# A change to a kernel

A Trainium2 kernel in raw Bass. Each change is traced through the code before it is run; then its result is given, and at the end why.

## The inputs

From the reference program:

~~~python
D_MODEL = 2048
BATCH = 1
SEQ = 256
DEPTH = 2
CHUNK = 64
N_MIXERS = 2
Q_BLOCK = 128
MLA_HEADS = 16
QK_NOPE = 128
QK_ROPE = 64
V_HEAD = 128
Q_LORA = 512
KV_LORA = 512
ROPE_THETA = 10000.0
MLA_QK = QK_NOPE + QK_ROPE
MLA_WIDTH = MLA_HEADS * V_HEAD
MLA_IN = Q_LORA + KV_LORA + QK_ROPE + MLA_WIDTH
ML_HEADS = 8
ML_QK = 128
ML_V = 256
ML_QK_WIDTH = ML_HEADS * ML_QK
ML_WIDTH = ML_HEADS * ML_V
CONV_W = 4
ML_IN = 2 * ML_QK_WIDTH + 2 * ML_WIDTH + 2 * ML_HEADS + ML_WIDTH
ALPHA = (2 * DEPTH) ** 0.25
BETA = (8 * DEPTH) ** -0.25
EPS = 1e-6
DEPTH_2 = 1
HEAD_DIM = 128
N_HEADS_A = D_MODEL // 256
N_KV_A = max(1, N_HEADS_A // 4)
N_HEADS_B = D_MODEL // 256
GRID_W = 64
NA_ROWS = 8
NA_COLS = 16
ROPE_AXIS_DIM = HEAD_DIM // 2
D_FF = -(-(8 * D_MODEL) // (3 * 256)) * 256
NORM_EPS = 1e-6
D_IN = sum(IN_SPLITS)
_drawn_inputs = setup_inputs
def setup_inputs(seed=0):
    out = dict(first_inputs(seed))
    for name, value in second_inputs(seed + 1).items():
        if name != "x":
            out[name + "_2"] = value
    return out
def setup_inputs(seed=0):
    import zlib
    import numpy as np
    out = dict(_drawn_inputs(seed))
    spreads = {}
    factors = {'mla_q_norm': 8.0,
     'mla_kv_norm': 8.0,
     'ml_conv_b': 8.0,
     'ml_head_norm': 8.0,
     'b_ada_2': 3.21,
     'norm1_w_2': 8.0,
     'q_norm_w_2': 8.0,
     'k_norm_w_2': 8.0,
     'nat_rpb_2': 8.0,
     'norm2_w_2': 3.644}
    for name, (base, spread) in spreads.items():
        noise = np.random.default_rng([zlib.crc32(name.encode()), seed]).standard_normal(out[name].shape)
        drawn = base * np.exp(spread * noise) if base else spread * noise
        out[name] = __import__('jax').numpy.asarray(drawn.astype(out[name].dtype))
    for name, factor in factors.items():
        out[name] = (out[name] * factor).astype(out[name].dtype)
    return out
~~~

## The kernel

This version passes the check below. Parts that the changes do not touch are left out, as marked.

~~~python
from contextlib import ExitStack
import concourse.bass as bass
from concourse import mybir
import numpy as np
ALU = mybir.AluOpType
ACT = mybir.ActivationFunctionType
AX_X = mybir.AxisListType.X
F32 = mybir.dt.float32
F32R = mybir.dt.float32r
I32 = mybir.dt.int32
P = 128
SEQ = 256
TOK = SEQ // P
D = 2048
KD = D // P
COLS = 1024
HALF = 512
RING = 4
# ... lines 19 to 23 left out
ML_H, ML_QK, ML_V = 8, 128, 256
ML_SCALE = float(ML_QK) ** -0.5
TAPS = 4
N_A, N_KV, HD = 8, 2, 128
GRID_W, NA_COLS, REL_R, REL_C = 64, 16, 6, 31
# ... lines 29 to 33 left out
for _name, _n in (("q_norm", 4), ("kv_norm", 4), ("ln_w0", 16), ("ln_b0", 16), ("head_norm", 16), ("conv_w", 64),
                  ("conv_b", 16), ("norm1", 16), ("norm2", 16), ("c", 16)):
# ... lines 36 to 38 left out
for _name, _n in (("ident", 128), ("inv_freq", 32), ("causal", 256), ("window", 64), ("toeplitz", 191),
                  ("cos", 128), ("sin", 128), ("select", 1024)):
# ... lines 41 to 49 left out
B_CONV = B_MO + 32
B_VOZ = B_CONV + 32
B_LO = B_VOZ + 96
# ... lines 53 to 55 left out
B_KB = B_QB + 16
B_VB = B_KB + 16
B_MERGE = B_VB + 16
B_WO = B_MERGE + 96
B_FFN = B_WO + 32
B_DOWN = B_FFN + 16 * FFN_PASSES
# ... lines 62 to 69 stand in the diff
GROUP = {}
LAST_IN_GROUP = {}
FREED = {}
SPLIT_BASE = {}
_total = {"act": 0, "dve": 0, "split": 0, "taps": 0, "product": 0}
_group, _last = 1, {0: None, 1: None}
for _entry in TURN_PLAN:
    _name, _who = _entry.split(":")
    _name, _, _at = _name.partition("@")
# ... lines 79 to 82 left out
    SPLIT_BASE[_name] = _total[_kind]
    _total[_kind] += int(_who[len(_kind):] or 1)
    FREED[_name] = (_kind, _total[_kind])
LAST_BLOCK = {"c": B_Z, "z0": B_Z + 16, "z1": B_QN, "qn0": B_QN + 4, "qn1": B_QR, "qr": B_KN, "kn0": B_KN + 4,
              "kn1": B_V, "v0": B_V + 4, "v1": B_MO, "mo0": B_MO + 16, "mo1": B_CONV, "mlq": B_CONV + 16,
              "mlk": B_VOZ, "lo0": B_LO + 16, "lo1": B_QA, "qa": B_KVA, "kva": B_QB, "qb": B_KB, "kb": B_VB,
              "vb": B_MERGE, "wo0": B_WO + 16, "wo1": B_FFN, "down0": B_DOWN + KF, "down1": B_DOWN + 2 * KF}
for _n, _name in enumerate(("mv0", "mv1", "mo_0", "mo_1", "mz0", "mz1")):
    LAST_BLOCK[_name] = B_VOZ + 16 * (_n + 1)
for _name, _end in (("ga0", 16), ("ga1", 32), ("gb0", 48), ("gb1", 64), ("oa0", 72), ("ob0", 80), ("oa1", 88),
                    ("ob1", 96)):
# ... lines 94 to 107 stand in the diff
for _name, _n in ADA_BESIDE.items():
    ADA_FIRST[_name] = sum(ADA_BESIDE[_m] for _m in ADA_FIRST)
N_UNITS = sum(ADA_BESIDE.values()) // KD
def two_block_kernel(nc, positions, x, xT, pack, const, gate_b, qk_norm, rpbT, mla_w_in, mla_w_qb, mla_w_kvb,
                     mla_w_out, ml_w_in, ml_w_out, ln_w, ln_b, w_ada, b_ada, w_in, w_oa, w_ob, w_out, w_gate, w_up,
                     w_down, final_w, out):
    K = 1024
    BASE = 16512
    with ExitStack() as ctx:
        def at(name, kb, shape, dt=F32):
            return nc.alloc_sbuf_tensor_at(name, shape, dt, offset=BASE + int(kb * K))
        def sem(name):
            return ctx.enter_context(nc.semaphore(name))
        raw = at("raw", 0, [P, RING, COLS])
        hi = at("hi", 16, [P, RING, COLS], F32R)
        lo = at("lo", 32, [P, RING, COLS], F32R)
        XH = at("XH", 48, [P, KD, SEQ], F32R)
        XL = at("XL", 64, [P, KD, SEQ], F32R)
# ... lines 126 to 152 left out
        qkT = at("qkT", 144, [P, ML_H, 2, SEQ])
        h_tok = at("h_tok", 144, [P, ML_H, TOK, ML_V])
        mv = at("mv", 160, [P, TOK, ML_H, ML_V + 1])
        conv_tmp = at("conv_tmp", 177, [P, 8, SEQ])
        oz = at("oz", 176.5, [P, TOK, D])
        z_tmp = at("z_tmp", 136, [P, TOK, COLS])
        decay = at("decay", 192.5, [P, 2, 384])
        select = at("select", 195.5, [8, ML_H, P])
# ... lines 161 to 186 left out
        ident = at("ident", 204, [P, P])
# ... lines 188 to 192 left out
        st = at("st", 206.25, [P, TOK, 4, 6])
        mvar = at("mvar", 206.4375, [P, TOK, 2])
        ss = at("ss", 206.46875, [P, 32])
        ra = at("ra", 206.59375, [P, 32])
        ry = at("ry", 206.71875, [P, 32])
# ... lines 198 to 215 left out
        gi = at("gi", 129, [8, SEQ])
        gf = at("gf", 130, [8, SEQ])
        ge = at("ge", 131, [8, SEQ])
        gF = at("gF", 132, [8, SEQ])
        gM = at("gM", 133, [8, SEQ])
        causal = at("causal", 134, [P, SEQ])
        G_col = at("G_col", 135, [P, TOK, ML_H])
        E_col = at("E_col", 135.0625, [P, TOK, ML_H])
        dens = at("dens", 135.125, [P, 16])
        dinv = at("dinv", 135.1875, [P, 16])
# ... lines 226 to 234 left out
        ps = ctx.enter_context(nc.psum_tensor("ps", [P, 8 * HALF], F32))
        w_landed = [sem(f"w_landed{i}") for i in range(RING)]
        hi_ready, lo_ready = sem("hi_ready"), sem("lo_ready")
        block_done = sem("block_done")
        tiles_turned = sem("tiles_turned")
        turn_done = sem("turn_done")
        tile_split = sem("tile_split")
        taps_done = sem("taps_done")
        product_done = sem("product_done")
        freed_sem = {"act": sem("act_freed"), "dve": sem("dve_freed"), "split": tile_split, "taps": taps_done,
                     "product": product_done}
        ada_landed = [sem(f"ada_landed{i}") for i in range(RING)]
        ada_used = sem("ada_used")
        acc_zero = sem("acc_zero")
        bias_landed = [sem(f"bias_landed{i}") for i in range(4)]
        s_dve, s_act = sem("s_dve"), sem("s_act")
        events = {}
        def ev(name):
            if name not in events:
                events[name] = sem("e_" + name)
            return events[name]
        def att_sems(tag):
# ... lines 257 to 264 stand in the diff
        def complete(name):
            if name in BANKS_BEFORE:
                return tiles_turned, BANKS_BEFORE[name] + 4
            return (block_done, LAST_BLOCK[name]) if name in LAST_BLOCK else (turn_done, TURN_COUNT[name])
        def grp(name):
            return GROUP[name] * 4 * HALF
        def T(name, tok, w=COLS):
# ... lines 272 to 282 left out
        flat = "p a b -> p (a b)"
        block = ctx.enter_context(nc.Block())
        @block.sync
        def _(sp):
            def rows(w, k):
                return w[bass.ds(k * P, P), :] if not isinstance(k, int) else w[k * P:(k + 1) * P, :]
            def stream(n0, nb, source):
                first = 0
                if n0 == 0:
                    for j in range(RING):
                        dst, src = source(j, j)
                        sp.dma_start(dst, src).then_inc(w_landed[j], 16)
                    first = 1
                with sp.Fori(first, nb // RING) as g:
                    for j in range(RING):
                        dst, src = source(RING * g + j, j)
                        sp.wait_ge(lo_ready, n0 + RING * g + j - RING + 1)
                        sp.dma_start(dst, src).then_inc(w_landed[j], 16)
            def plain(w, c0):
                return lambda k, j: (raw[:, j, :], rows(w, k)[:, c0:c0 + COLS])
            def head_cols(w, per, h0, nh, off, width):
                def source(k, j):
                    src = rows(w, k).rearrange("p (h e) -> p h e", e=per)[:, h0:h0 + nh, off:off + width]
# ... lines 306 to 332 left out
            def two_rows(k, j):
                src = pairs[k] if isinstance(k, int) else pairs[bass.ds(k, 1), :, :, :].rearrange("b p a n -> (b p) a n")
# ... lines 335 to 362 left out
        def _(pool):
# ... lines 364 to 370 left out
            def ada_units(u0, u1):
# ... lines 372 to 378 left out
                if u0 == 0:
# ... lines 380 to 382 left out
                    u0 = 1
# ... lines 384 to 386 left out
            def init_acc(i, acc, b0, n, zeroed):
                nc.gpsimd.memset(acc, 0.0).then_inc(acc_zero, 1)
                pool.wait_ge(acc_zero, zeroed)
                pool.dma_start(acc[0:1, :], b_ada[0:1, b0:b0 + n]).then_inc(bias_landed[i], 16)
# ... lines 391 to 406 left out
            for half in range(2):
                load("small2", small_raw[:, :, 32 * half:32 * half + 8],
                     ml_w_in[0][:, 6144 + 8 * half:6152 + 8 * half].rearrange("(k p) n -> p k n", p=P))
            init_acc(1, acc_g[:, :], 2 * D, D, 2)
            ada_units(5, 7)
            pool.wait_ge(*complete("gates"))
            for half in range(2):
                load("gate_bias", gate_bias[32 * half:32 * half + 8, :], gate_b[8 * half:8 * half + 8, :])
# ... lines 415 to 421 stand in the diff
            load("tables2", sin2[:, :, :].rearrange(flat), cst("sin"))
            load("tables2", qkn[:, 0, :], qk_norm[0:1, :].partition_broadcast(P))
            load("tables2", qkn[:, 1, :], qk_norm[1:2, :].partition_broadcast(P))
            load("toep", toep[:, :], cst("toeplitz"))
            load("window", window[:, :], cst("window"))
            nc.gpsimd.memset(rel[:, :, :], 0.0).then_inc(ev("rel_zero"), 1)
# ... lines 428 to 431 left out
            pool.wait_ge(*complete("ada1"))
            init_acc(2, acc_s[:, :, :].rearrange(flat), 3 * D, 2 * D, 3)
            pool.wait_ge(*complete("g1"))
# ... lines 435 to 439 left out
        def _(act):
            own = [0]
            def link(ins):
                own[0] += 1
                ins.then_inc(s_act, 1)
                act.wait_ge(s_act, own[0])
            def hi_block(n, j, count):
# ... lines 447 to 449 left out
                nc.scalar.copy(hi[:, j, :], raw[:, j, :]).then_inc(hi_ready, 1)
            def first4(n0):
                for j in range(RING):
                    hi_block(n0 + j, j, landed(n0 + j, j))
            def rest(n0, nb):
                c0 = landed(n0, 0)
# ... lines 456 to 463 stand in the diff
                return grp(name)
            def bank_turned(name, n):
                act.wait_ge(tiles_turned, BANKS_BEFORE[name] + n + 1)
            def each_tok(name, dst, func=None, scale=1.0, width=COLS, src=lambda ap: ap):
                turn(name)
                for tok in range(TOK):
                    if func is not None:
                        ins = nc.scalar.activation(dst(tok), src(T(name, tok, width)), func)
                    elif scale != 1.0:
                        ins = nc.scalar.mul(dst(tok), src(T(name, tok, width)), scale)
                    else:
                        ins = nc.scalar.copy(dst(tok), src(T(name, tok, width)))
                ins.then_inc(freed_sem["act"], 1)
            def whole(name, dst, scale=1.0, width=4 * HALF):
                g = turn(name)
                src = ps[:, g:g + width]
                (nc.scalar.mul(dst, src, scale) if scale != 1.0 else nc.scalar.copy(dst, src)) \
                    .then_inc(freed_sem["act"], 1)
            def operand_full(names, event, gain, shift):
                for n, name in enumerate(names):
                    g = grp(name)
                    for k in range(8):
                        kk = 8 * n + k
                        if k % 2 == 0:
                            bank_turned(name, k // 2)
                        if kk >= 4 and kk % 2 == 0:
                            act.wait_ge(tile_split, SPLIT_BASE[names[0]] + kk // 2 - 1)
# ... lines 491 to 495 left out
            def half_squares(q, event, scratch):
                for tok in range(TOK):
                    act.wait_ge(ev(event), 2 * q + tok + 1)
                    nc.scalar.activation(scratch(tok, q), X[:, tok, q * COLS:(q + 1) * COLS], ACT.Square,
                                         accum_out=ss[:, 2 * q + tok:2 * q + tok + 1]).then_inc(ev("x_squares"), 1)
            def rms_tile(n, squares):
                act.wait_ge(ev("x_squares"), squares)
                act.wait_ge(ev("rms"), n)
                nc.scalar.mul(h_norm[:, 1, :], X[:, 1, :], ry[:, 1:2]).then_inc(ev("h_normed"), 1)
# ... lines 505 to 584 left out
            for q, name in enumerate(("mlq", "mlk")):
# ... lines 586 to 592 left out
                for k in range(8):
                    act.wait_ge(taps_done, 8 * q + k + 1)
                    nc.scalar.activation(qkT[:, k, q, :], conv_tmp[:, k, :], ACT.Silu).then_inc(ev("qk"), 1)
# ... lines 596 to 601 left out
            def v_out(name, q):
                each_tok(name, lambda t: mv[:, t, 4 * q:4 * q + 4, 0:ML_V],
                         src=lambda ap: ap.rearrange("p (h e) -> p h e", e=ML_V))
# ... lines 605 to 607 left out
            nc.scalar.activation(ge[:, :], ge[:, :], ACT.Ln, bias=1.0).then_inc(ev("log1p"), 1)
            rest(B_VOZ + 16, 16)
            act.wait_ge(ev("stabiliser"), 1)
            nc.scalar.activation(gF[:, :], gF[:, :], ACT.Exp, scale=-1.0).then_inc(ev("exp_m"), 1)
            first4(B_VOZ + 32)
            v_out("mv1", 1)
            rest(B_VOZ + 32, 16)
            first4(B_VOZ + 48)
            each_tok("mo_0", lambda t: oz[:, t, 0:COLS], ACT.Sigmoid)
# ... lines 617 to 635 stand in the diff
                        if u >= 4:
# ... lines 637 to 649 stand in the diff
            act.wait_ge(ev("rel"), 64)
            nc.scalar.copy(rel_parts[:, :, :], rel[:, :, :]).then_inc(ev("rel_hi"), 1)
            rest(B_LO + 16, 16)
            first4(B_QA)
            for name, kc0, kc1 in (("biasa", 0, 40), ("biasb", 40, GRID_W)):
                g = turn(name)
# ... lines 656 to 660 left out
                ins.then_inc(freed_sem["act"], 1)
# ... lines 662 to 667 left out
            act.wait_ge(freed_sem["dve"], FREED["ada1"][1])
# ... lines 669 to 689 left out
            for n, (name, sig) in enumerate((("ga0", sig_a), ("ga1", sig_a), ("gb0", sig_b), ("gb1", sig_b))):
                first4(B_MERGE + 16 * (n + 1))
                c0 = n % 2 * COLS
# ... lines 693 to 698 left out
            for name in ("mTa", "mTb"):
                g = grp(name)
                for k in range(4):
                    k0 = (8 if name == "mTb" else 0) + 2 * k
# ... lines 703 to 754 left out
            for tok in range(TOK):
                nc.scalar.mul(X[:, tok, 0:COLS], X[:, tok, 0:COLS], ry[:, tok:tok + 1]).then_inc(ev("result0"), 1)
        @block.vector
        def _(dve):
            own = [0]
            def mark(ins):
                own[0] += 1
                ins.then_inc(s_dve, 1)
                return own[0]
            def after(n):
                dve.wait_ge(s_dve, n)
            def link(ins):
                after(mark(ins))
# ... lines 768 to 771 left out
            def ada_block(u, k):
# ... lines 773 to 779 left out
                nc.vector.scalar_tensor_tensor(out=acc, in0=ada_raw[:, m % RING, :], scalar=c_act[:, k:k + 1], in1=acc,
                                               op0=ALU.mult, op1=ALU.add).then_inc(ada_used, 1)
            def first4(n0):
                for j in range(RING):
                    lo_block(n0 + j, j)
            def rest(n0, nb, name=None, hooks=()):
                if name not in ADA_BESIDE and not hooks:
                    with dve.Fori(1, nb // RING) as g:
                        for j in range(RING):
# ... lines 789 to 799 stand in the diff
                        hooks[done]()
            def turn(name):
                dve.wait_ge(*complete(name))
                return grp(name)
            def free(ins):
                ins.then_inc(freed_sem["dve"], 1)
            rms_done = [0]
            def rsqrt(n, scale, src, event=None):
                a, y, t = ra[:, 0:n], ry[:, 0:n], rt[:, 0:n]
                link(nc.vector.tensor_scalar(a, src, scale, EPS, ALU.mult, ALU.add))
                link(nc.vector.tensor_scalar(t.bitcast(I32), a.bitcast(I32), 1, None, ALU.logical_shift_right))
                link(nc.vector.tensor_scalar(y.bitcast(I32), t.bitcast(I32), -1.0, 1597463007.0, ALU.mult, ALU.add))
                for _i in range(3):
                    link(nc.vector.scalar_tensor_tensor(out=t, in0=y, scalar=-0.5, in1=y, op0=ALU.mult, op1=ALU.mult))
                    link(nc.vector.tensor_tensor(t, t, a, ALU.mult))
                    ins = nc.vector.scalar_tensor_tensor(out=y, in0=t, scalar=1.5, in1=y, op0=ALU.add, op1=ALU.mult)
                    if event is not None and _i == 2:
                        rms_done[0] += 1
                        ins.then_inc(event, 1)
                        dve.wait_ge(event, rms_done[0])
                    else:
                        link(ins)
# ... lines 822 to 828 left out
            def residual(name, q):
# ... lines 830 to 837 left out
                for tok in range(TOK):
                    if tok == 0:
                        after(n_first)
                    else:
                        dve.wait_ge(freed_sem["dve"], FREED[name][1])
# ... lines 843 to 850 left out
            def split_operand(first, event):
                for k in range(0, KD, 2):
                    src = tmp[:, (k % 4) * SEQ:(k % 4 + 2) * SEQ]
# ... lines 854 to 1009 left out
            for q, name in enumerate(("mlq", "mlk")):
                first4((B_CONV + 16, B_VOZ)[q])
                g = turn(name)
                n0 = own[0]
                for s in range(1, TAPS):
                    for k in range(8):
# ... lines 1016 to 1024 left out
                        ins.then_inc(taps_done, 1) if s == TAPS - 1 else mark(ins)
# ... lines 1026 to 1039 left out
            dve.wait_ge(freed_sem["dve"], FREED["gates"][1])
            link(nc.vector.tensor_scalar(ge[:, :], gf[:, :], -1.0, None, ALU.mult))
            nc.vector.tensor_tensor(ge[:, :], ge[:, :], gf[:, :], ALU.min).then_inc(ev("neg_abs"), 1)
# ... lines 1043 to 1047 left out
            link(nc.vector.tensor_tensor(gi[:, :], gi[:, :], gF[:, :], ALU.subtract))
            link(nc.vector.tensor_tensor_scan(gM[:, :], gi[:, :], gi[:, :], 0.0, ALU.max, ALU.max))
            mark(nc.vector.tensor_scalar(ge[:, :], gM[:, :], -1.0, None, ALU.mult))
            nc.vector.tensor_tensor(gF[:, :], gF[:, :], gM[:, :], ALU.add).then_inc(ev("stabiliser"), 1)
            rest(B_VOZ + 16, 16, "mv1")
            first4(B_VOZ + 32)
            rest(B_VOZ + 32, 16, "mo_0")
# ... lines 1055 to 1062 stand in the diff
                    o = oz[:, tok, q * COLS:(q + 1) * COLS]
                    ins = nc.vector.tensor_tensor(o, o, z_tmp[:, tok, :], ALU.mult)
# ... lines 1065 to 1130 stand in the diff
            first4(B_QA)
            dve.wait_ge(ev("rel_hi"), 1)
            nc.vector.tensor_tensor(rel_parts[64:, :, :], rel[64:, :, :], rel_parts[64:, :, :].bitcast(F32),
                                    ALU.subtract).then_inc(ev("rel_parts"), 1)
            residual("lo1", 1)
            mean_and_rstd()
# ... lines 1137 to 1149 left out
            def rms_rows(n_squares, src):
                dve.wait_ge(ev("x_squares"), n_squares)
                if src is None:
                    src = ss[:, 4:6]
# ... lines 1154 to 1164 left out
            def norm_heads(x, heads, which):
                sq = tmp[:, 0:heads * HD].rearrange("p (h e) -> p h e", e=HD)
# ... lines 1167 to 1308 left out
            def ffn_out(p, parity):
# ... lines 1310 to 1315 left out
                nc.vector.tensor_tensor(FL[sl], tmp[:, :].rearrange("p (k t) -> p k t", k=4), FH[sl].bitcast(F32),
                                        ALU.subtract).then_inc(ev("ffn_lo"), 1)
# ... lines 1318 to 1331 left out
            dve.wait_ge(freed_sem["act"], FREED["g2"][1])
# ... lines 1333 to 1348 left out
        def _(pe):
            mm = nc.tensor.matmul
            def start(name):
                if LAST_IN_GROUP[name] is not None:
                    kind, n = FREED[LAST_IN_GROUP[name]]
                    pe.wait_ge(freed_sem[kind], n)
# ... lines 1355 to 1361 stand in the diff
                    j = b % RING
                    pe.wait_ge(lo_ready, n0 + b + 1)
                    for sub in range(per_block):
                        k = b * per_block + sub
                        if need is not None:
                            pe.wait_ge(*need(k))
                        for tok in range(TOK):
                            xh, xl = (m[:, k, tok * P:(tok + 1) * P] for m in (H, L))
                            for x, w, first in ((xh, hi, k == 0), (xh, lo, False), (xl, hi, False)):
                                for c in range(COLS // per_block // HALF):
                                    o = g + (2 * tok + c) * HALF
                                    c0 = (sub + c) * HALF
# ... lines 1374 to 1379 stand in the diff
                        o = g + m * SEQ
                        ins = mm(ps[:, o:o + SEQ], w[:, j, m * P:(m + 1) * P], x(k),
                                 start=first and lead and m % 2 == 0, stop=last and w is lo, skip_group_check=True)
                ins.then_inc(block_done, 1)
            def feature_major(name, n0, nb, H, L, need=None, per=1):
                g = start(name)
                for j in range(RING):
                    pe.wait_ge(lo_ready, n0 + j + 1)
                    if need is not None:
                        pe.wait_ge(need[0], need[1] + j // per + 1)
                    feature_block(g, j, j, lambda k: H[:, k, :], lambda k: L[:, k, :], j == 0,
                                  nb == RING and j == RING - 1)
                if nb > RING:
                    with pe.Fori(1, nb // RING) as gg:
                        for j in range(RING):
                            pe.wait_ge(lo_ready, RING * gg + (n0 + j + 1))
                            if need is not None:
                                pe.wait_ge(need[0], RING // per * gg + (need[1] + j // per + 1))
# ... lines 1398 to 1407 left out
            def transposes(name, tiles):
                g = start(name)
                for n, (o, src) in enumerate(tiles):
                    ins = nc.tensor.transpose(ps[0:src.shape[1], g + o:g + o + P], src, ident[:, :])
                    if name in BANKS_BEFORE and n % 4 == 3:
                        ins.then_inc(tiles_turned, 1)
                if name not in BANKS_BEFORE:
                    done(ins)
            def operand_tiles(src, k0):
                return [(k * SEQ + tok * P, src[:, tok, (k0 + k) * P:(k0 + k + 1) * P])
                        for k in range(8) for tok in range(TOK)]
            def attention(S, units, pr, prT, yt, keys, operands, values):
                for i in range(units + 6):
                    if i < units:
# ... lines 1422 to 1427 left out
                        for n, (q, kk) in enumerate(ops):
                            ins = mm(ps[:, b:b + nk], q, kk, start=(n == 0), stop=(n == len(ops) - 1),
                                     skip_group_check=True)
# ... lines 1431 to 1466 left out
            pe.wait_ge(ev("ident"), 16)
            pe.wait_ge(freed_sem["act"], FREED["kr"][1])
# ... lines 1469 to 1473 left out
            transposes("cT", operand_tiles(c_tok, 0))
# ... lines 1475 to 1487 left out
            pe.wait_ge(freed_sem["act"], FREED["krT"][1])
# ... lines 1489 to 1495 left out
            token_major("mo0", B_MO, 16, XH, XL, lambda k: (A1["lo"], k + 1))
            token_major("mo1", B_MO + 16, 16, XH, XL)
            pe.wait_ge(ev("normed"), 2)
            transposes("x1Ta", operand_tiles(X, 0))
            transposes("x1Tb", operand_tiles(X, 8))
            feature_major("mlq", B_CONV, 16, XH, XL, (tile_split, SPLIT_BASE["x1Ta"]), 2)
# ... lines 1502 to 1559 stand in the diff
                pe.wait_ge(ada_used, 16 * units)
                for vec in range(2):
                    for k in range(KD):
                        o = g + 16 * vec + k
                        ins = mm(ps[:, o:o + 1], acc_s[:, vec, k * P:(k + 1) * P], ones[:, 0:1], start=True, stop=True,
                                 skip_group_check=True)
                done(ins)
# ... lines 1567 to 1575 left out
            for name, kc0, kc1 in (("biasa", 0, 40), ("biasb", 40, GRID_W)):
                g = start(name)
                for kc in range(kc0, kc1):
                    o = g + (kc - kc0) // 10 * HALF + (kc - kc0) % 10 * N_A * REL_R
                    c0 = GRID_W - 1 - kc
# ... lines 1581 to 1586 left out
            transposes("hTa", operand_tiles(h_norm, 0))
            transposes("hTb", operand_tiles(h_norm, 8))
            token_major("qa", B_QA, 16, XH, XL, lambda k: (tile_split, SPLIT_BASE["hTa"] + k // 2 + 1))
# ... lines 1590 to 1596 left out
            pe.wait_ge(freed_sem["act"], FREED["kaT"][1])
# ... lines 1598 to 1613 left out
            transposes("mTa", operand_tiles(merged, 0))
            m_tiles = lambda k: (tile_split, SPLIT_BASE["mTa"] + k // 2 + 1)
            token_major("wo0", B_WO, 16, XH, XL, m_tiles, blocks=(0, 5))
            pe.wait_ge(ev("merged"), 4)
            transposes("mTb", operand_tiles(merged, 8))
# ... lines 1619 to 1622 left out
            transposes("h2Ta", operand_tiles(h_norm, 0))
# ... lines 1624 to 1666 left out
    for half in range(2):
# ... lines 1668 to 1671 left out
    tok = np.arange(SEQ)
# ... lines 1673 to 1713 left out
~~~

## The check

Each version is built for the chip and then run in the instruction-level simulator with its race detector on. The run must end, and the outputs must be finite and agree with the reference within bounds. A version can fail by a data race, a semaphore race, a deadlock, NaN or inf, wrong values, a read of memory that it has not written, or a refusal by the build. The simulator fills memory that was never written with NaN and refuses most reads of bytes that still belong to an earlier tile.

## Change 1, to the kernel above

~~~diff
--- before.py
+++ after.py
@@ -62,8 +62,8 @@
 N_BLOCKS = B_DOWN + 2 * KF
 TURN_PLAN = (
     "c:dve z0:act kr:act krt@0:act z1@1:act cT:split8 qn0:act qn1:act qr:act kn0:dve kn1:dve v0:act v1:act qrT:act krT:act "
-    "mo0:dve mo1:dve x1Ta:split4 x1Tb:split4 mlq:taps8 mlk:taps8 mv0:act gates:dve mv1:act mo_0:act mo_1:act "
-    "mz0:act mz1:act lo0@0:dve lo1:dve biasa:act biasb:act ada1:dve g1:act hTa:split4 hTb:split4 qa:act kva:act qb:act kb:act vb:act "
+    "mo0:dve mo1:dve x1Ta@1:split4 x1Tb:split4 mlq:taps8 mlk:taps8 mv0:act gates:dve mv1:act mo_0:act mo_1:act "
+    "mz0:act mz1@0:act yTa:split8 lo0:dve yTb:split8 lo1@1:dve biasa:act biasb:act ada1:dve g1:act hTa:split4 hTb:split4 qa:act kva:act qb:act kb:act vb:act "
     "qaT:act kaT:act ga0:act ga1:act gb0:act gb1:act oa0:dve ob0:dve oa1:dve ob1:dve "
     "mTa:split4 wo0:dve mTb:split4 wo1@1:dve ada2:dve h2Ta:split4 h2Tb:split4").split() \
     + [f"ffn{i}:product1" for i in range(FFN_PASSES)] + ["g2:act", "down0:dve", "down1:dve"]
@@ -94,14 +94,14 @@
     LAST_BLOCK[_name] = B_MERGE + _end
 for _p in range(FFN_PASSES):
     LAST_BLOCK[f"ffn{_p}"] = B_FFN + 16 * (_p + 1)
-BANKS_BEFORE = {_name: 4 * _n for _n, _name in enumerate(("cT", "x1Ta", "x1Tb", "hTa", "hTb", "mTa", "mTb", "h2Ta",
+BANKS_BEFORE = {_name: 4 * _n for _n, _name in enumerate(("cT", "x1Ta", "x1Tb", "yTa", "yTb", "hTa", "hTb", "mTa", "mTb", "h2Ta",
                                                           "h2Tb"))}
 TURN_COUNT = {}
 for _name in GROUP:
     if _name not in LAST_BLOCK and _name not in BANKS_BEFORE:
         TURN_COUNT[_name] = len(TURN_COUNT) + 1
 ADA_BESIDE = {"z0": 16, "z1": 16, "mo0": 16, "mo1": 16, "mlq": 12, "mlk": 12, "mv0": 20, "mv1": 16, "mo_0": 20,
-              "mo_1": 20, "mz0": 14, "mz1": 14,
+              "mo_1": 20, "mz0": 6, "mz1": 6, "lo0": 16,
               "qa": 16, "kb": 8, "vb": 16, "ga0": 22, "ga1": 22, "gb0": 22, "gb1": 22, "oa0": 6, "ob0": 6, "oa1": 6,
               "ob1": 6, "wo0": 20, "wo1": 20}
 ADA_FIRST = {}
@@ -257,8 +257,8 @@
             return {n: sem(f"{tag}_{n}") for n in ("scored", "maxed", "exped", "turned", "copied", "summed", "scaled",
                                                    "backed", "hi", "lo")}
         A1, A3 = att_sems("mla"), att_sems("blk")
-        M2 = {n: sem(f"ml_{n}") for n in ("prep", "prepc", "st", "bc", "arg", "exp", "w", "pv", "h", "sq", "y", "yT",
-                                          "hi", "lo")}
+        M2 = {n: sem(f"ml_{n}") for n in ("prep", "prepc", "st", "bc", "arg", "exp", "w", "pv", "h", "sq", "y",
+                                          "hi")}
         def col(name, k):
             o = PACK[name][0] + k
             return pk[:, o:o + 1]
@@ -415,7 +415,7 @@
             load("causal", causal[:, :], cst("causal"))
             load("select", select[:, :, :].rearrange(flat), cst("select", 0, 8))
             ada_units(7, 12)
-            pool.wait_ge(M2["lo"], 16)
+            pool.wait_ge(tile_split, SPLIT_BASE["yTb"] + 8)
             load("rows1", *bcast(row_w[:, :], ln_w[1:2, :]))
             load("rows1", *bcast(row_b[:, :], ln_b[1:2, :]))
             load("tables2", cos2[:, :, :].rearrange(flat), cst("cos"))
@@ -456,8 +456,9 @@
                 with act.Fori(1, nb // RING) as g:
                     for j in range(RING):
                         hi_block(RING * g + (n0 + j), j, 16 * g + c0)
-            def rest_blocks(n0, b0, b1):
+            def rest_blocks(n0, b0, b1, before=lambda b: None):
                 for b in range(b0, b1):
+                    before(b)
                     hi_block(n0 + b, b % RING, landed(n0 + b, b % RING))
             def turn(name):
                 act.wait_ge(*complete(name))
@@ -617,19 +618,13 @@
             rest(B_VOZ + 48, 16)
             first4(B_VOZ + 64)
             each_tok("mo_1", lambda t: oz[:, t, COLS:], ACT.Sigmoid)
-            rest(B_VOZ + 64, 16)
-            first4(B_VOZ + 80)
-            each_tok("mz0", lambda t: z_tmp[:, t, :], ACT.Silu)
-            rest(B_VOZ + 80, 16)
-            first4(B_LO)
-            act.wait_ge(ev("z_used"), 1)
-            each_tok("mz1", lambda t: z_tmp[:, t, :], ACT.Silu)
-            for i in range(ML_H + 2):
-                if i < ML_H:
-                    act.wait_ge(M2["arg"], i + 1)
-                    nc.scalar.activation(decay[:, i % 2, :], decay[:, i % 2, :], ACT.Exp).then_inc(M2["exp"], 1)
-                if i >= 2:
-                    h = i - 2
+            def heads_before(b):
+                if b >= 6 and (b - 6) % 4 == 0:
+                    h = (b - 6) // 4
+                    act.wait_ge(M2["arg"], h + 1)
+                    nc.scalar.activation(decay[:, h % 2, :], decay[:, h % 2, :], ACT.Exp).then_inc(M2["exp"], 1)
+                if b >= 9 and (b - 9) % 4 == 0:
+                    h = (b - 9) // 4
                     for tok in range(TOK):
                         u = 2 * h + tok
                         act.wait_ge(M2["h"], u + 1)
@@ -637,13 +632,20 @@
                             act.wait_ge(M2["sq"], u - 3)
                         nc.scalar.activation(tmp[:, (u % 4) * ML_V:(u % 4 + 1) * ML_V], h_tok[:, h, tok, :], ACT.Square,
                                              accum_out=ss[:, u:u + 1]).then_inc(M2["sq"], 1)
-            for h in range(ML_H):
-                act.wait_ge(M2["yT"], h + 1)
-                for half in range(2):
-                    k = 2 * h + half
-                    nc.scalar.mul(XH[:, k, :], ps[:, h * HALF + half * SEQ:h * HALF + (half + 1) * SEQ],
-                                  col("head_norm", k)).then_inc(M2["hi"], 1)
-            rest(B_LO, 16)
+            rest_blocks(B_VOZ + 64, 4, 20, heads_before)
+            each_tok("mz0", lambda t: z_tmp[:, t, :], ACT.Silu)
+            rest_blocks(B_VOZ + 64, 20, 36, heads_before)
+            act.wait_ge(ev("z_used"), 1)
+            each_tok("mz1", lambda t: z_tmp[:, t, :], ACT.Silu)
+            for name, k0, b0, b1 in (("yTa", 0, 4, 8), ("yTb", 8, 8, 16)):
+                for k in range(8):
+                    if k % 2 == 0:
+                        bank_turned(name, k // 2)
+                    o = grp(name) + k * SEQ
+                    nc.scalar.mul(XH[:, k0 + k, :], ps[:, o:o + SEQ], col("head_norm", k0 + k)).then_inc(M2["hi"], 1)
+                    if k0 == 0 and k == 3:
+                        heads_before(37)
+                rest_blocks(B_LO, b0, b1)
             first4(B_LO + 16)
             act.wait_ge(ev("toep"), 16)
             nc.scalar.copy(toep_r[:, :], toep[:, :]).then_inc(ev("toep_r"), 1)
@@ -789,11 +791,14 @@
                             lo_block(RING * g + (n0 + j), j)
                     return
                 rest_blocks(n0, RING, nb, nb, name, hooks)
-            def rest_blocks(n0, b0, b1, nb, name=None, hooks=()):
+            def rest_blocks(n0, b0, b1, nb, name=None, hooks=(), before=lambda b: None, beside=None):
+                name, start = beside or (name, 0)
+                nb -= start
                 count = ADA_BESIDE.get(name, 0)
                 for b in range(b0, b1):
+                    before(b)
                     lo_block(n0 + b, b % RING)
-                    done = b - RING
+                    done = b - start - RING
                     for m in range(count * done // (nb - RING), count * (done + 1) // (nb - RING)):
                         ada_block((ADA_FIRST[name] + m) // KD, (ADA_FIRST[name] + m) % KD)
                     if done < len(hooks):
@@ -1055,8 +1060,6 @@
             first4(B_VOZ + 48)
             rest(B_VOZ + 48, 16, "mo_1")
             first4(B_VOZ + 64)
-            rest(B_VOZ + 64, 16, "mz0")
-            first4(B_VOZ + 80)
             def gate_z(name, q):
                 dve.wait_ge(freed_sem["act"], FREED[name][1])
                 for tok in range(TOK):
@@ -1065,66 +1068,89 @@
                     if tok == 0:
                         mark(ins)
                 ins.then_inc(ev("z_used"), 1)
-            gate_z("mz0", 0)
-            rest(B_VOZ + 80, 16, "mz1")
-            first4(B_LO)
+            def decay_argument(h):
+                b = 4 * HALF
+                if h == 0:
+                    dve.wait_ge(M2["prep"], 1)
+                    mark(nc.vector.tensor_copy(G_col[:, :, :].rearrange(flat), ps[:, 6 * HALF:6 * HALF + 16]))
+                    nc.vector.tensor_copy(E_col[:, :, :].rearrange(flat), ps[:, 6 * HALF + 16:6 * HALF + 32]) \
+                      .then_inc(M2["prepc"], 1)
+                    dve.wait_ge(M2["prepc"], 1)
+                    after(own[0])
+                    dve.wait_ge(ev("causal"), 16)
+                dve.wait_ge(M2["bc"], h + 1)
+                if h >= 2:
+                    dve.wait_ge(M2["pv"], 2 * (h - 1))
+                mark(nc.vector.scalar_tensor_tensor(out=decay[:, h % 2, 0:SEQ], in0=ps[:, b:b + SEQ],
+                                                    scalar=G_col[:, 0, h:h + 1], in1=causal[:, :], op0=ALU.add,
+                                                    op1=ALU.add))
+                nc.vector.scalar_tensor_tensor(out=decay[:, h % 2, SEQ:SEQ + P], in0=ps[:, b + P:b + SEQ],
+                                               scalar=G_col[:, 1, h:h + 1], in1=causal[:, 0:P], op0=ALU.add,
+                                               op1=ALU.add).then_inc(M2["arg"], 1)
+            def weights(h):
+                dve.wait_ge(M2["exp"], h + 1)
+                dve.wait_ge(M2["st"], h + 1)
+                nc.vector.scalar_tensor_tensor(out=decay[:, h % 2, :], in0=ps[:, 5 * HALF:5 * HALF + 384],
+                                               scalar=ML_SCALE, in1=decay[:, h % 2, :], op0=ALU.mult, op1=ALU.mult) \
+                  .then_inc(M2["w"], 1)
+            def head_result(h):
+                for tok in range(TOK):
+                    u = 2 * h + tok
+                    b = (6 + tok) * HALF
+                    dve.wait_ge(M2["pv"], u + 1)
+                    d = dens[:, u:u + 1]
+                    link(nc.vector.tensor_scalar(d, ps[:, b + ML_V:b + ML_V + 1], -1.0, None, ALU.mult))
+                    link(nc.vector.tensor_tensor(d, d, ps[:, b + ML_V:b + ML_V + 1], ALU.max))
+                    link(nc.vector.tensor_tensor(d, d, E_col[:, tok, h:h + 1], ALU.max))
+                    link(nc.vector.reciprocal(dinv[:, u:u + 1], d))
+                    nc.vector.tensor_scalar(h_tok[:, h, tok, :], ps[:, b:b + ML_V], dinv[:, u:u + 1], None,
+                                            ALU.mult).then_inc(M2["h"], 1)
+            def norm_factors(u0):
+                if u0:
+                    dve.wait_ge(M2["y"], u0)
+                dve.wait_ge(M2["sq"], u0 + 8)
+                rsqrt(8, 1.0 / ML_V, ss[:, u0:u0 + 8])
+            def gated(u0, n):
+                dve.wait_ge(ev("z_used"), 1 + u0 // 8)
+                for u in range(u0, u0 + n):
+                    h, tok = u // 2, u % 2
+                    o = oz[:, tok, h * ML_V:(h + 1) * ML_V]
+                    nc.vector.scalar_tensor_tensor(out=o, in0=h_tok[:, h, tok, :], scalar=ry[:, u % 8:u % 8 + 1], in1=o,
+                                                   op0=ALU.mult, op1=ALU.mult).then_inc(M2["y"], 1)
+            def heads_before(b):
+                if b >= 5 and (b - 5) % 4 == 0:
+                    decay_argument((b - 5) // 4)
+                if b >= 6 and (b - 6) % 4 == 0:
+                    weights((b - 6) // 4)
+                if b >= 8 and b % 4 == 0:
+                    head_result(b // 4 - 2)
+                if b == 23:
+                    gate_z("mz0", 0)
+                if b == 26:
+                    norm_factors(0)
+                if b in (27, 31):
+                    gated(b - 27, 4)
+            rest_blocks(B_VOZ + 64, 4, 16, 16, "mz0", before=heads_before)
+            rest_blocks(B_VOZ + 64, 16, 20, 32, before=heads_before)
+            rest_blocks(B_VOZ + 64, 20, 32, 32, before=heads_before, beside=("mz1", 16))
+            rest_blocks(B_VOZ + 64, 32, 36, 36, before=heads_before)
+            head_result(7)
+            def split_y(name, k0):
+                for k in range(8):
+                    dve.wait_ge(M2["hi"], k0 + (k | 1) + 1)
+                    o = grp(name) + k * SEQ
+                    nc.vector.scalar_tensor_tensor(out=XL[:, k0 + k, :], in0=ps[:, o:o + SEQ],
+                                                   scalar=col("head_norm", k0 + k),
+                                                   in1=XH[:, k0 + k, :].bitcast(F32), op0=ALU.mult, op1=ALU.subtract) \
+                      .then_inc(tile_split, 1)
+            split_y("yTa", 0)
+            rest_blocks(B_LO, 4, 6, 16, "lo0")
             gate_z("mz1", 1)
-            dve.wait_ge(M2["prep"], 1)
-            mark(nc.vector.tensor_copy(G_col[:, :, :].rearrange(flat), ps[:, 6 * HALF:6 * HALF + 16]))
-            nc.vector.tensor_copy(E_col[:, :, :].rearrange(flat), ps[:, 6 * HALF + 16:6 * HALF + 32]) \
-              .then_inc(M2["prepc"], 1)
-            dve.wait_ge(M2["prepc"], 1)
-            after(own[0])
-            dve.wait_ge(ev("causal"), 16)
-            for i in range(ML_H + 2):
-                if i < ML_H:
-                    h = i
-                    b = (2 + h % 2) * HALF
-                    dve.wait_ge(M2["bc"], h + 1)
-                    if h >= 2:
-                        dve.wait_ge(M2["pv"], 2 * (h - 1))
-                    mark(nc.vector.scalar_tensor_tensor(out=decay[:, h % 2, 0:SEQ], in0=ps[:, b:b + SEQ],
-                                                        scalar=G_col[:, 0, h:h + 1], in1=causal[:, :], op0=ALU.add,
-                                                        op1=ALU.add))
-                    nc.vector.scalar_tensor_tensor(out=decay[:, h % 2, SEQ:SEQ + P], in0=ps[:, b + P:b + SEQ],
-                                                   scalar=G_col[:, 1, h:h + 1], in1=causal[:, 0:P], op0=ALU.add,
-                                                   op1=ALU.add).then_inc(M2["arg"], 1)
-                if 1 <= i <= ML_H:
-                    h = i - 1
-                    b = (h % 2) * HALF
-                    dve.wait_ge(M2["exp"], h + 1)
-                    dve.wait_ge(M2["st"], h + 1)
-                    nc.vector.scalar_tensor_tensor(out=decay[:, h % 2, :], in0=ps[:, b:b + 384], scalar=ML_SCALE,
-                                                   in1=decay[:, h % 2, :], op0=ALU.mult, op1=ALU.mult) \
-                      .then_inc(M2["w"], 1)
-                if i >= 2:
-                    h = i - 2
-                    for tok in range(TOK):
-                        u = 2 * h + tok
-                        b = (4 + u % 4) * HALF
-                        dve.wait_ge(M2["pv"], u + 1)
-                        d = dens[:, u:u + 1]
-                        link(nc.vector.tensor_scalar(d, ps[:, b + ML_V:b + ML_V + 1], -1.0, None, ALU.mult))
-                        link(nc.vector.tensor_tensor(d, d, ps[:, b + ML_V:b + ML_V + 1], ALU.max))
-                        link(nc.vector.tensor_tensor(d, d, E_col[:, tok, h:h + 1], ALU.max))
-                        link(nc.vector.reciprocal(dinv[:, u:u + 1], d))
-                        nc.vector.tensor_scalar(h_tok[:, h, tok, :], ps[:, b:b + ML_V], dinv[:, u:u + 1], None,
-                                                ALU.mult).then_inc(M2["h"], 1)
-            dve.wait_ge(M2["sq"], 16)
-            dve.wait_ge(ev("z_used"), 2)
-            rsqrt(16, 1.0 / ML_V, ss[:, 0:16])
-            for u in range(16):
-                h, tok = u // 2, u % 2
-                o = oz[:, tok, h * ML_V:(h + 1) * ML_V]
-                nc.vector.scalar_tensor_tensor(out=o, in0=h_tok[:, h, tok, :], scalar=ry[:, u:u + 1], in1=o,
-                                               op0=ALU.mult, op1=ALU.mult).then_inc(M2["y"], 1)
-            for k in range(KD):
-                b = (k // 2) * HALF + (k % 2) * SEQ
-                dve.wait_ge(M2["hi"], (k | 1) + 1)
-                nc.vector.scalar_tensor_tensor(out=XL[:, k, :], in0=ps[:, b:b + SEQ], scalar=col("head_norm", k),
-                                               in1=XH[:, k, :].bitcast(F32), op0=ALU.mult, op1=ALU.subtract) \
-                  .then_inc(M2["lo"], 1)
-            rest(B_LO, 16)
+            norm_factors(8)
+            gated(8, 8)
+            rest_blocks(B_LO, 6, 8, 16, "lo0")
+            split_y("yTb", 8)
+            rest_blocks(B_LO, 8, 16, 16, "lo0")
             first4(B_LO + 16)
             residual("lo0", 0)
             rest(B_LO + 16, 16)
@@ -1355,7 +1381,8 @@
                 return grp(name)
             def done(ins):
                 ins.then_inc(turn_done, 1)
-            def token_major(name, n0, nb, H, L, need=None, width=COLS, per_block=1, blocks=None):
+            def token_major(name, n0, nb, H, L, need=None, width=COLS, per_block=1, blocks=None,
+                            then=lambda b: None):
                 b0, b1 = blocks or (0, nb)
                 g = start(name) if b0 == 0 else grp(name)
                 for b in range(b0, b1):
@@ -1374,6 +1401,7 @@
                                     ins = mm(ps[:, o:o + HALF], x, w[:, j, c0:c0 + HALF], start=first,
                                              stop=(k == nb * per_block - 1 and x is xl), skip_group_check=True)
                     ins.then_inc(block_done, 1)
+                    then(b)
             def feature_block(g, k, j, H, L, first, last):
                 for m in range(8):
                     for w, x, lead in ((hi, H, True), (hi, L, False), (lo, H, False)):
@@ -1502,58 +1530,63 @@
             feature_major("mlk", B_CONV + 16, 16, XH, XL)
             token_major("mv0", B_VOZ, 16, XH, XL)
             small_linear("gates", 40, 2)
-            for n, name in enumerate(("mv1", "mo_0", "mo_1", "mz0", "mz1")):
+            for n, name in enumerate(("mv1", "mo_0", "mo_1")):
                 token_major(name, B_VOZ + 16 * (n + 1), 16, XH, XL)
-            pe.wait_ge(freed_sem["act"], FREED["mz1"][1])
-            pe.wait_ge(ev("exp_m"), 1)
-            for n, src in enumerate((gi, gF)):
+            def prepare_heads():
+                pe.wait_ge(freed_sem["act"], FREED["mo_1"][1])
+                pe.wait_ge(ev("exp_m"), 1)
+                for n, src in enumerate((gi, gF)):
+                    for tok in range(TOK):
+                        o = 6 * HALF + 16 * n + 8 * tok
+                        ins = nc.tensor.transpose(ps[:, o:o + 8], src[:, tok * P:(tok + 1) * P], ident[0:8, 0:8])
+                ins.then_inc(M2["prep"], 1)
+                pe.wait_ge(ev("select"), 16)
+                pe.wait_ge(ev("qk"), 16)
+            def head_scores(h):
+                if h >= 1:
+                    pe.wait_ge(M2["arg"], h)
+                b = 4 * HALF
+                mm(ps[:, b:b + SEQ], select[:, h, :], ge[:, :], start=True, stop=True,
+                   skip_group_check=True).then_inc(M2["bc"], 1)
+                if h >= 1:
+                    pe.wait_ge(M2["w"], h)
+                b = 5 * HALF
+                kk, qq = qkT[:, h, 1, :], qkT[:, h, 0, :]
+                mm(ps[:, b:b + SEQ], kk[:, 0:P], qq, start=True, stop=True, skip_group_check=True)
+                mm(ps[:, b + SEQ:b + SEQ + P], kk[:, P:SEQ], qq[:, P:SEQ], start=True, stop=True,
+                   skip_group_check=True).then_inc(M2["st"], 1)
+            def head_values(h):
+                pe.wait_ge(M2["w"], h + 1)
+                d = decay[:, h % 2, :]
                 for tok in range(TOK):
-                    o = 6 * HALF + 16 * n + 8 * tok
-                    ins = nc.tensor.transpose(ps[:, o:o + 8], src[:, tok * P:(tok + 1) * P], ident[0:8, 0:8])
-            ins.then_inc(M2["prep"], 1)
-            pe.wait_ge(ev("select"), 16)
-            pe.wait_ge(ev("qk"), 16)
-            for i in range(ML_H + 1):
-                if i < ML_H:
-                    h = i
-                    if h >= 2:
-                        pe.wait_ge(M2["arg"], h - 1)
-                    b = (2 + h % 2) * HALF
-                    mm(ps[:, b:b + SEQ], select[:, h, :], ge[:, :], start=True, stop=True,
-                       skip_group_check=True).then_inc(M2["bc"], 1)
-                    if h >= 2:
-                        pe.wait_ge(M2["w"], h - 1)
-                    b = (h % 2) * HALF
-                    kk, qq = qkT[:, h, 1, :], qkT[:, h, 0, :]
-                    mm(ps[:, b:b + SEQ], kk[:, 0:P], qq, start=True, stop=True, skip_group_check=True)
-                    mm(ps[:, b + SEQ:b + SEQ + P], kk[:, P:SEQ], qq[:, P:SEQ], start=True, stop=True,
-                       skip_group_check=True).then_inc(M2["st"], 1)
-                if i >= 1:
-                    h = i - 1
-                    pe.wait_ge(M2["w"], h + 1)
-                    d = decay[:, h % 2, :]
-                    for tok in range(TOK):
-                        u = 2 * h + tok
-                        if u >= 4:
-                            pe.wait_ge(M2["h"], u - 3)
-                        elif u >= 2:
-                            pe.wait_ge(M2["prepc"], 1)
-                        b = (4 + u % 4) * HALF
-                        parts = [(d[:, 0:P], 0)] if tok == 0 else [(d[:, P:SEQ], 0), (d[:, SEQ:SEQ + P], 1)]
-                        for n, (w, s) in enumerate(parts):
-                            ins = mm(ps[:, b:b + ML_V + 1], w, mv[:, s, h, :], start=(n == 0),
-                                     stop=(n == len(parts) - 1), skip_group_check=True)
-                        ins.then_inc(M2["pv"], 1)
-            for h in range(ML_H):
-                pe.wait_ge(M2["y"], 2 * h + 2)
-                for half in range(2):
-                    for tok in range(TOK):
-                        o = h * HALF + half * SEQ + tok * P
-                        c0 = h * ML_V + half * P
-                        ins = nc.tensor.transpose(ps[:, o:o + P], oz[:, tok, c0:c0 + P], ident[:, :])
-                ins.then_inc(M2["yT"], 1)
-            pe.wait_ge(M2["lo"], 8)
-            token_major("lo0", B_LO, 16, XH, XL, lambda k: (M2["lo"], k + 1))
+                    if h >= 1:
+                        pe.wait_ge(M2["h"], 2 * (h - 1) + tok + 1)
+                    else:
+                        pe.wait_ge(M2["prepc"], 1)
+                    b = (6 + tok) * HALF
+                    parts = [(d[:, 0:P], 0)] if tok == 0 else [(d[:, P:SEQ], 0), (d[:, SEQ:SEQ + P], 1)]
+                    for n, (w, s) in enumerate(parts):
+                        ins = mm(ps[:, b:b + ML_V + 1], w, mv[:, s, h, :], start=(n == 0),
+                                 stop=(n == len(parts) - 1), skip_group_check=True)
+                    ins.then_inc(M2["pv"], 1)
+            def heads_after(b):
+                if b == 0:
+                    prepare_heads()
+                if b % 4 == 0:
+                    head_scores(b // 4)
+                if b % 4 == 3:
+                    head_values(b // 4)
+            token_major("mz0", B_VOZ + 64, 16, XH, XL, then=heads_after)
+            token_major("mz1", B_VOZ + 80, 16, XH, XL, then=lambda b: heads_after(16 + b))
+            pe.wait_ge(M2["w"], ML_H)
+            pe.wait_ge(M2["y"], 8)
+            pe.wait_ge(M2["h"], 16)
+            transposes("yTa", operand_tiles(oz, 0))
+            y_tiles = lambda k: (tile_split, SPLIT_BASE["yTa"] + k + 1)
+            token_major("lo0", B_LO, 16, XH, XL, y_tiles, blocks=(0, 6))
+            pe.wait_ge(M2["y"], 16)
+            transposes("yTb", operand_tiles(oz, 8))
+            token_major("lo0", B_LO, 16, XH, XL, y_tiles, blocks=(6, 16))
             token_major("lo1", B_LO + 16, 16, XH, XL)
             def ada_columns(name, units):
                 g = start(name)
~~~

### Trace

1. Hunks in order.
- TURN_PLAN: x1Ta@1, mz1@0, new yTa and yTb (split8 each), lo0 default, lo1@1.
- BANKS_BEFORE gains yTa and yTb. ADA_BESIDE: mz0 6, mz1 6, lo0 16.
- M2 loses "yT" and "lo".
- Pool's wait moves to tile_split.
- ACT: rest_blocks gets `before`; exps and squares move into the mz0/mz1 blocks; XH is written from yTa/yTb.
- DVE: rest_blocks gets `before`/`beside`; the head helpers are interleaved; rsqrt runs in two halves; split_y is new.
- PE: token_major gets `then`; scores and values are interleaved; transposes use yTa/yTb.

2. Groups. Lines 79 to 82 are left out; the old overrides fit a toggle starting from `_group = 1`. Then mo0 is 0, mo1 1, x1Ta 1, x1Tb 0, mlq 1, mlk 0, mv0 1, gates 0, mv1 1, mo_0 0, mo_1 1, mz0 0, mz1 0, yTa 1, lo0 0, yTb 1, lo1 1, biasa 0, biasb 1. Groups from biasa onward are as before. mlq waits for x1Ta's splits, mlk for x1Tb's, gates for mlk, mv0 for mlq. mz0 and mz1 hold banks 0-3 while heads use 4 (bc), 5 (st), 6 and 7 (prep, pv). So no `start=True` of a head clears bits of an open mz accumulation.

3. Do head writes enter group 1 too early? After mz0 block 0, `prepare_heads` waits `FREED["mo_1"]` and exp_m. ACT frees mo_1 right after hi blocks 0-3, which need nothing from the heads. PE then transposes into bank 6. DVE copies it before lo block 5, and values(0) waits prepc. Closed.

4. Counts, with b measured from B_VOZ+64. DVE: decay_argument at b=5..33 gives h=0..7; weights at 6..34 gives 0..7; head_result at 8..32 gives 0..6, then the explicit `head_result(7)`. ACT: exp at 6..34; squares at 9..33 give 0..6, and `heads_before(37)` gives h=7 without an exp, since 31 is no multiple of 4. PE: scores after 0..28, values after 3..31. All eight heads are served once.

5. Deadlock, first trip. PE after block 0 issues bc(0) and st(0). DVE before lo 5 meets bc≥1 and gives arg 1. ACT before hi 6 gives exp 1. DVE before lo 6 gives w 1. PE after block 3 waits w≥1. Are lo 4 and 5 possible while PE stands after block 3? If slot reuse waits on block_done, as a ring of four needs (lines 447-449 are left out), they need blocks 0 and 1 only. Free.

6. Middle trip, h=4. PE after block 16 waits arg≥4 (DVE before lo 17), issues bc(4), then waits w≥4 (before lo 18). values(3) after block 15 already needed w≥4; lo 16 and 17 need blocks 12 and 13, both done. exp(3) is before hi 18, and ACT's squares of head 2 at b=17 need head_result(2) at DVE b=16, whose pv comes after block 11. `start("mz1")` waits for ACT to free mz0, after hi 19, which needs block 15. DVE at b=20 waits pv≥8, given before mz1 starts. gate_z at b=23 follows lo 22, whose hi comes after ACT's mz0. Nothing circles.

7. Last trip. values(7) after block 31 needs w≥8 (before lo 34) and h≥13 and 14 (head_result(6) at b=32). lo 34 needs block 30. Then lo 35, head_result(7), h=16. PE waits w≥8, y≥8 (gated at b=27 and 31), h≥16, and transposes yTa. The trip ends without a stall.

8. Banks under reuse. bc(h) in bank 4 waits arg≥h; st(h) in bank 5 waits w≥h; pv in 6+tok waits h≥2(h-1)+tok+1, the final read of that bank. yTa overwrites banks 4-7: `start` covers only mo_1, but the w, h waits cover 5-7, and w≥8 implies arg 8 for bank 4. Each decay_argument's first read signals only s_dve, while PE waits arg from the second. Both are on VectorE's FIFO, and ACT's exp and DVE's weights follow before the next w.

9. SBUF reuse. h_tok and qkT share 144: both have 512 fp32 per head, so head_result(h) overwrites only qkT[h], after pv(h), which follows st(h) on PE. decay[h%2] is rewritten after pv≥2(h-1). z_tmp occupies 136-144, above dinv ending at 135.25; ACT rewrites it after z_used≥1. XH is written after yTa banks turned, hence after mz1's matmuls. tmp and ada_raw addresses are left out, so the new overlap of adaLN accumulation with decay cannot be read; no printed line makes them collide.

10. Statistics. norm_factors(0) at b=26 waits sq≥8, met by ACT at b=21. It writes ry 0-7; gated uses `u % 8`. The second call waits y≥8 before overwriting ry, then sq≥16. Are h_tok reads safe on the same engine? sq depends on ACT having waited h, so yes. Is gate_z's tok 0 product, only marked, safe? rsqrt's links wait for higher s_dve values, covering it in both halves. `1 + u0 // 8` demands z_used 1, 1, then 2; oz columns 0:1024 are heads 0-3. Correct.

11. y operands. operand_tiles puts four transposes in each bank, so bank_turned fits; starts 12 and 16 in BANKS_BEFORE match PE's order. ACT reads k=0,1; DVE waits `(k | 1) + 1`, so the two never read one bank together. Eight incs match split8. yTb's start waits FREED["yTa"], and y_tiles(8) is SPLIT_BASE["yTa"]+9, the first of yTb.

12. lo0 order. PE blocks 0-5 need split yTa and lo 4 and 5, which DVE does before gate_z. ACT makes hi 4-7 (blocks 0-3 done) and then waits for yTb. DVE: gate_z, norm, gated(8,8) give y 16; lo 6, 7; split yTb. PE after block 5 needs y 16. Sound.

13. adaLN. 6+6+16 equals 28, the old 14+14, so 192 products precede lo1. With beside=("mz1", 16), `nb` is 16 and done runs 0..11; the three lo0 segments run 0..11 too. The calls without a name have count 0. Pool's last unit needs DVE's work in lo0 blocks 8-15, which needs no toep; ACT waits toep only after first4(B_LO+16). Pool's tile_split wait follows the last oz, h_tok and yTb reads, so its loads over that space stay ordered.

14. Weighing. Every wait followed has a producer, and each reused bank or buffer has an ordering. The riskiest new access is yTa's write into banks 4-7 with a start wait naming only mo_1; `pe.wait_ge(M2["w"], ML_H)` with `pe.wait_ge(M2["h"], 16)` closes it. What remains is the unseen placement of tmp and ada_raw. The forecast is a pass.

Verdict before the run: it passes the check (chance of passing: 85 in 100).

### Result

The version passed the check.

## Why change 1 passed

A near version failed with a data race:

~~~text
RaceCondition: Single-core race (core 0)
READ(raw_49) without proper synchronization with prior op WRITE(raw_49) that updates w_landed0 to 1024, but this READ only waited on w_landed0 >= 1008. The prior op is SDMA packets on HWDGE queue of SP (qSPDynamicHW) engines 0,1,2,3,4,5,6,7,8,9,10,11,12,13,14,15 (#254 on engine 0).
Prior Instruction I-1142 :  SP DMACopy out=[dt.float32@raw_49_set:[[4096, 128], [1, 1024]], R64[SP_bcreg0_lo:SP_bcreg0_hi]] in=[dt.float32@in_ml_w_out_dram_set:R[SP_tmp_1140][[2048, 128], [1, 1024]], R64[SP_bcreg0_lo:SP_bcreg0_hi]] queue=qSPDynamicHW mode=Copy oob_is_err=True cce_op=AluOpType.bypass single_packet=False ant_dge_precooked=True  update:S[w_landed0]+=16
[cut]
~~~

From that version to this one:

~~~diff
--- before.py
+++ after.py
@@ -647,5 +647,4 @@
                         heads_before(37)
                 rest_blocks(B_LO, b0, b1)
-            rest(B_LO, 16)
             first4(B_LO + 16)
             act.wait_ge(ev("toep"), 16)
~~~

The easiest break is the weight ring's bookkeeping. Loops that once handled 16 blocks per product are now cut at head events, and every block must still be split exactly once by ACT. The printed ranges do that. After `first4(B_VOZ + 64)`, the calls with 4, 20 and 20, 36 run through the first four lo0 blocks. `rest_blocks(B_LO, b0, b1)` then does 4 to 7 and 8 to 15, and `first4(B_LO + 16)` opens lo1. DVE's cuts cover the same blocks.

The near version kept `rest(B_LO, 16)` after those calls, so ACT split lo0's blocks 4 to 15 a second time. Each repeated wait names a load that landed long before, so it holds nothing back, while SP reloads the slots for later blocks. The message shows this: the read of `raw` had waited only for `w_landed0 >= 1008`, while the unordered write from `ml_w_out` raises it to 1024, one load later. That write is likely lo1's first block. The extra `hi_ready` increments, 12 in all, would also let DVE run ahead; not run. The rule comes from the message: a read needs proper synchronization with the load it overlaps. Dropping that one line removes the fault.

On a chip. No chip run of this version is shown, and a pass in the simulator leaves that open.

The trace in hindsight. The forecast was right. Steps 5 to 8 decided it: recounted, `w`, `h`, `pv`, `arg` and `y` reach the values waited for, and banks 4 to 7 are reused only after their reads. Step 12 follows ACT's "hi 4-7" and then yTb, but no step counts that ACT splits each lo0 block once, which is the neighbour's fault; the printed ranges 4 to 8 and 8 to 16 close it. Step 2 rested on left-out lines for the group toggle, step 5 on left-out lines for slot reuse, and step 9 left the addresses of `tmp` and `ada_raw` open. The pass settles these for the simulator only.

To carry over. When a ring consumer's loop is cut into pieces around other work, list each engine's block ranges and confirm that every block is handled exactly once; a leftover loop repeats waits that are already met and reads slots being reloaded.
